# A change to a kernel

A Trainium2 kernel in raw Bass. Each change is traced through the code before it is run; then its result is given, and at the end why.

## The inputs

From the reference program:

~~~python
D_MODEL = 1024
BATCH = 1
SEQ = 512
DEPTH = 1
CHUNK = 64
BAND_PREV = 8
BAND = (BAND_PREV + 1) * CHUNK
REL_CLIP = 256
N_REL = REL_CLIP + CHUNK
W_A = D_MODEL // 2
HEAD_A = 64
H_A = W_A // HEAD_A
W_B = D_MODEL // 2
HEAD_B = 64
H_B = W_B // HEAD_B
DECAY_LORA = 64
A_LORA = 64
GATE_LORA = 128
D_FF = 4 * D_MODEL
ATT_COLS = 3 * W_A
RWKV_COLS = 3 * W_B + DECAY_LORA + A_LORA + GATE_LORA
GATE_COLS = 2 * D_MODEL
IN_COLS = ATT_COLS + RWKV_COLS + GATE_COLS
RMS_EPS = 1e-6
GN_EPS = HEAD_B * 1e-5
NEG_INF = -1e30
DEPTH_2 = 2
N_EVEN = (DEPTH_2 + 1) // 2
N_ODD = DEPTH_2 // 2
MIX_WIDTH = D_MODEL
HALF = MIX_WIDTH // 2
ML_HEADS = 4
ML_HD = HALF // ML_HEADS
ML_CHUNK = 64
FOX_HEADS = 8
FOX_HD = HALF // FOX_HEADS
FOX_QBLOCK = 128
SSM_HEADDIM = 64
SSM_HEADS = HALF // SSM_HEADDIM
SSM_GROUPS = 2
SSM_HPG = SSM_HEADS // SSM_GROUPS
SSM_STATE = 128
SSM_CONV = 4
SSM_CHUNK = 128
SSM_CONV_CH = HALF + 2 * SSM_GROUPS * SSM_STATE
POOL_WINDOWS = (2, 4, 8, 16)
FFN_CONV = 3
def setup_inputs(seed=0):
    out = dict(first_inputs(seed))
    for name, value in second_inputs(seed + 1).items():
        if name != "x":
            out[name + "_2"] = value
    return out
def setup_inputs(seed=0):
    import zlib
    import numpy as np
    out = dict(_drawn_inputs(seed))
    spreads = {}
    factors = {'ev_ml_norm_2': 8.0,
     'od_conv_b_2': 8.0,
     'od_d_skip_2': 8.0,
     'od_ssm_norm_2': 8.0,
     'od_pool_b_2': 8.0,
     'od_pool_scale_2': 2.824,
     'ffn_conv_b_2': 6.562}
    for name, (base, spread) in spreads.items():
        noise = np.random.default_rng([zlib.crc32(name.encode()), seed]).standard_normal(out[name].shape)
        drawn = base * np.exp(spread * noise) if base else spread * noise
        out[name] = __import__('jax').numpy.asarray(drawn.astype(out[name].dtype))
    for name, factor in factors.items():
        out[name] = (out[name] * factor).astype(out[name].dtype)
    return out
~~~

## The kernel

This version passes the check below. Parts that the changes do not touch are left out, as marked.

~~~python
from contextlib import ExitStack
import numpy as np
import concourse.bass as bass
from concourse import mybir
F32 = mybir.dt.float32
F32R = mybir.dt.float32r
BF16 = mybir.dt.bfloat16
I32 = mybir.dt.int32
ALU = mybir.AluOpType
ACT = mybir.ActivationFunctionType
AX_X = mybir.AxisListType.X
P = 128
T = 512
NT = T // P
D = 1024
KD = D // P
HALF = D // 2
KH = HALF // P
HEADS = 8
HD = 64
ML_HEADS = 4
# ... lines 22 to 24 left out
FF1 = 4096 // P
FF2 = 2816 // P
NEG = -1e30
RMS_EPS = 1e-6
LN_EPS = 1e-5
GN_EPS = HD * 1e-5
# ... lines 31 to 46 left out
AT_FIRST, APART = 3, 2
UNIT = 8
RING = 3
SPLIT = 3
# ... lines 51 to 67 left out
    at, out = 0, {}
# ... lines 69 to 74 left out
        self.sem, self.base = sem, 0
    def at(self, n):
        return self.base + n
    def close(self, n):
        self.base += n
class Chain:
    def __init__(self, sem):
        self.sem, self.n = sem, 0
    def mark(self, ins):
        self.n += 1
        ins.then_inc(self.sem, 1)
        return self.n
    def link(self, eng, ins):
        eng.wait_ge(self.sem, self.mark(ins))
class Weights:
# ... lines 90 to 100 left out
    def free(self, ins, signal=None, n=0):
# ... lines 102 to 117 left out
    def round_high(self, act, scalar, upto=None):
        while self.highs < (self.ahead() if upto is None else min(self.ahead(), upto)):
            u = self.highs
            act.wait_ge(self.landed[u % RING], 16 * (u // RING + 1))
            if u >= SPLIT:
                act.wait_ge(*self.release[u - SPLIT])
            scalar.activation(self.split[:, u % SPLIT, 0, :], self.raw[:, u % RING, :],
                              ACT.Copy).then_inc(self.high_done, 1)
            self.highs += 1
# ... lines 127 to 134 left out
class Before:
    def __init__(self, pe, act, dve, pool, high, ready, counts, order=tuple(range(KD))):
        self.order = order
        self.pe, self.act, self.dve, self.pool, self.counts = pe, act, dve, pool, counts
        self.high, self.ready = high, ready
    def count(self, signal):
        return sum(n for sig, n in self.counts if sig is signal)
    def close(self):
        for signal, n in self.counts:
            signal.close(n)
def network(nc, x_t, vectors, constants, rel_rev, stream, bias_line, bias_rows, gate_rows, out_t):
    n_units = stream.shape[0]
    ctx = ExitStack()
    with ctx:
# ... lines 149 to 155 left out
        xs = sb("x_split", [P, 2, KD, T], F32R)
# ... lines 157 to 164 left out
        hidden1 = split_over("hidden1_split", 0, FF1 // 2)
# ... lines 166 to 176 left out
        col = sb("col", [P, 128])
# ... lines 178 to 181 left out
        ps = ctx.enter_context(nc.psum_tensor("ps", [P, 8, T], F32))
        def v(name, i=0, n=1, rows=P):
            a = vec_cols[name][0] + i
            return vec[0:rows, a:a + n]
# ... lines 186 to 188 left out
        ident = c("ident")
        eps_of = {RMS_EPS: c("eps", 0, 1), LN_EPS: c("eps", 1, 1), GN_EPS: c("eps", 2, 1)}
        one = ones[:, 0:1]
        dve_chain = Chain(sem("dve_chain"))
        act_chain = Chain(sem("act_chain"))
        pool_chain = Chain(sem("pool_chain"))
# ... lines 195 to 198 left out
        wts = Weights(raw_units, split_units, [sem(f"unit_landed_{i}") for i in range(RING)], sem("unit_high"),
                      sem("unit_low"), sem("unit_used"), stream, n_units)
        tile_ready = Signal(sem("tile_ready"))
        tile_read = Signal(sem("tile_read"))
        read_act = Signal(sem("tile_read_act"))
        act_out = Signal(sem("act_out"))
        act_out2 = Signal(sem("act_out2"))
        dve_out = Signal(sem("dve_out"))
        dve_out2 = Signal(sem("dve_out2"))
        dve_out3 = Signal(sem("dve_out3"))
        high_out = Signal(sem("high_out"))
        low_out = Signal(sem("low_out"))
# ... lines 211 to 218 left out
        norm_pe = Signal(sem("norm_pe"))
        norm_act = Signal(sem("norm_act"))
        norm_dve = Signal(sem("norm_dve"))
        norm_pool = Signal(sem("norm_pool"))
        norm_high = Signal(sem("norm_high"))
        norm_low = Signal(sem("norm_low"))
        norm_low2 = Signal(sem("norm_low2"))
        side_pe, side_act, side_dve = Signal(sem("side_pe")), Signal(sem("side_act")), Signal(sem("side_dve"))
        V, S, TE, G = nc.vector, nc.scalar, nc.tensor, nc.gpsimd
        def bank(b, a=0, n=T, rows=slice(0, P)):
            return ps[rows, b, a:a + n]
        def tok(k, c0, n=P):
            return slice(c0 * P, c0 * P + n)
        def half(hh):
            return slice(HD * (hh % 2), HD * (hh % 2) + HD)
        def split_product(pe, out, n_k, rhs, signal, n, ready=None, shift=None):
            for k in range(n_k):
                if ready is not None:
                    ready(pe, k)
                high, low = wts.take(pe)
                last = k == n_k - 1
                TE.matmul(out, high, rhs(0, k), start=(k == 0), stop=False)
                TE.matmul(out, high, rhs(1, k), start=False, stop=False)
                ins = TE.matmul(out, low, rhs(0, k), start=False, stop=last and shift is None)
                wts.free(ins, signal if last else None, n)
            if shift is not None:
                ins = shift(pe, out)
            ins.then_inc(signal.sem, 1)
        def first_products(pe, rhs, before):
# ... lines 248 to 250 left out
            def high_part(m, i):
# ... lines 252 to 254 left out
                high, low = weights(m, k)
                TE.matmul(bank(m), high, rhs(0, k), start=(i == 0), stop=False)
                TE.matmul(bank(m), low, rhs(0, k), start=False, stop=False)
            def low_part(m, i):
                k = before.order[i]
                high, _ = weights(m, k)
                return TE.matmul(bank(m), high, rhs(1, k), start=False, stop=(i == UNIT - 1))
            for i in range(UNIT - APART):
                before.high(pe, before.order[i])
                for m in range(AT_FIRST):
                    high_part(m, i)
                before.ready(pe, before.order[i])
                for m in range(AT_FIRST):
                    low_part(m, i)
            for m in range(AT_FIRST):
                for i in range(UNIT - APART, UNIT):
                    if m == 0:
                        before.high(pe, before.order[i])
                    high_part(m, i)
                    if m == 0:
                        before.ready(pe, before.order[i])
                    ins = low_part(m, i)
# ... lines 277 to 283 stand in the diff
                if beside is not None:
                    beside(pe, 1)
            for m in range(0 if before is None else AT_FIRST, n_tiles):
                if m >= 4:
# ... lines 288 to 294 stand in the diff
            u0 = wts.lows
            @block.sync
            def _(sp):
                wts.load(sp)
            @block.gpsimd
            def _(pool):
                if before is not None:
                    wts.subtract_low(pool, G, u0 + 1)
                    before.pool(pool)
                wts.subtract_low(pool, G)
            if act:
                @block.scalar
                def _(a):
                    wts.round_high(a, S)
        def of(t):
            return lambda half, k: t[:, half, k, :]
        def nothing(engine):
            pass
        def xt(t):
            return x[:, t, :]
        def wt(a):
            return lambda t: w[:, a + t, :]
        SQ_SUM, X_SUM, SQ, NEG_MEAN = 46, 47, 48, 45
        LAST_SQ = SQ + (KD - 1) % 2
        FACTOR, MEAN, SUMS = 7, 6, 5
        def column_sums(pe, b, a, tiles):
            for i in range(NT):
                for j, tile in enumerate(tiles):
                    ins = TE.matmul(bank(b, a + i, 1), tile[:, tok(0, i)], one, start=(j == 0),
                                    stop=(j == len(tiles) - 1))
            ins.then_inc(norm_pe.sem, 1)
        def spread_columns(pe, b, at):
            for i in range(NT):
                ins = TE.matmul(bank(b, i * P, P), col[:, at + i:at + i + 1].to_broadcast([P, P]), ident,
                                start=True, stop=True)
            ins.then_inc(norm_pe.sem, 1)
        def factor_pe(pe, squares, dve_n=1):
            column_sums(pe, SUMS, 4, squares)
            pe.wait_ge(norm_dve.sem, norm_dve.at(dve_n))
            spread_columns(pe, FACTOR, 8)
        def factor_act(act, n_pe, eps, mean_of=D):
            act.wait_ge(norm_pe.sem, norm_pe.at(n_pe))
            S.activation(col[:, 8:12], bank(SUMS, 4, 4), ACT.Sqrt, scale=1.0 / mean_of,
                         bias=eps_of[eps]).then_inc(norm_act.sem, 1)
        def factor_dve(dve, n_act):
            dve.wait_ge(norm_act.sem, norm_act.at(n_act))
            V.reciprocal(col[:, 8:12], col[:, 8:12]).then_inc(norm_dve.sem, 1)
        def root_after_linear(act, eps, n_dve):
            act.wait_ge(norm_dve.sem, norm_dve.at(n_dve))
            S.activation(col[:, 8:12], col[:, 4:8], ACT.Sqrt, bias=eps_of[eps]).then_inc(norm_act.sem, 1)
        def squares_after_linear(pe):
            pe.wait_ge(norm_dve.sem, norm_dve.at(0))
            column_sums(pe, SUMS, 4, (w[:, SQ_SUM, :],))
            pe.wait_ge(norm_act.sem, norm_act.at(0))
            column_sums(pe, FACTOR, 4, (w[:, LAST_SQ, :],))
            pe.wait_ge(norm_dve.sem, norm_dve.at(2))
            spread_columns(pe, FACTOR, 8)
        def mean_square_dve(dve):
            square = col[:, 4:8]
            dve.wait_ge(norm_pe.sem, norm_pe.at(1))
            dve_chain.link(dve, V.tensor_scalar(square, bank(SUMS, 4, 4), 1.0 / D, None, ALU.mult))
            dve.wait_ge(norm_pe.sem, norm_pe.at(2))
# ... lines 357 to 359 left out
        def in_pairs(dve, first, second):
            marks = []
            for t in range(KD + 1):
                if t < KD:
                    marks.append(dve_chain.mark(first(t)))
                if t >= 1:
                    dve.wait_ge(dve_chain.sem, marks[t - 1])
                    second(t - 1)
        def subtract_low(eng, src, t, sig):
            eng.tensor_tensor(xs[:, 1, t, :], src, xs[:, 0, t, :].bitcast(F32), ALU.subtract).then_inc(sig.sem, 1)
        def scale_dve(dve, gain, tmp, n_pe):
            def low(t):
                dve.wait_ge(norm_high.sem, norm_high.at(t + 1))
                subtract_low(V, w[:, tmp + t, :], t, norm_low)
            dve.wait_ge(norm_pe.sem, norm_pe.at(n_pe))
            for t in range(KD):
                V.scalar_tensor_tensor(w[:, tmp + t, :], xt(t), v(gain, t), bank(FACTOR), ALU.mult,
                                       ALU.mult).then_inc(norm_dve.sem, 1)
                if t % 2 == 0 and t:
                    low(t - 1)
            low(KD - 1)
        def scale_act(act, tmp, n_dve):
            for t in range(KD):
                act.wait_ge(norm_dve.sem, norm_dve.at(n_dve + t + 1))
                S.activation(xs[:, 0, t, :], w[:, tmp + t, :], ACT.Copy).then_inc(norm_high.sem, 1)
        def scale_pool(pool, tmp):
            for t in range(0, KD, 2):
                pool.wait_ge(norm_high.sem, norm_high.at(t + 1))
                subtract_low(G, w[:, tmp + t, :], t, norm_low2)
        def high_scaled(pe, t):
            pe.wait_ge(norm_high.sem, norm_high.at(t + 1))
        def ready_scaled(pe, t):
            if t:
                pe.wait_ge(norm_low.sem, norm_low.at((t + 1) // 2))
            pe.wait_ge(norm_low2.sem, norm_low2.at(t // 2 + 1))
        def first_norm():
            SQS, SUM, TMP = 30, 38, 40
            def pe(p):
                p.wait_ge(con_landed, 16)
                p.wait_ge(norm_act.sem, norm_act.at(KD))
                p.wait_ge(norm_dve.sem, norm_dve.at(1))
                factor_pe(p, (w[:, SUM, :], w[:, SQS + KD - 1, :]), dve_n=2)
            def act(a):
                for t in range(KD):
                    if t % 2 == 0:
                        a.wait_ge(x_landed[t // 2], 16)
                    S.activation(w[:, SQS + t, :], xt(t), ACT.Square).then_inc(norm_act.sem, 1)
                a.wait_ge(con_landed, 16)
                factor_act(a, 1, RMS_EPS)
                wts.round_high(a, S, 2)
                scale_act(a, TMP, 2)
            def dve(d):
                for t in range(1, KD - 1):
                    d.wait_ge(norm_act.sem, norm_act.at(t + 1))
                    ins = V.tensor_tensor(w[:, SUM, :], w[:, SQS if t == 1 else SUM, :], w[:, SQS + t, :], ALU.add)
                    if t < KD - 2:
                        dve_chain.link(d, ins)
                ins.then_inc(norm_dve.sem, 1)
                factor_dve(d, KD + 1)
                d.wait_ge(vec_landed, 16)
                scale_dve(d, "pre_mix_g", TMP, 2)
            return Before(pe=pe, act=act, dve=dve, pool=lambda p: scale_pool(p, TMP), high=high_scaled,
                          ready=ready_scaled,
                          counts=((norm_pe, 2), (norm_act, KD + 1), (norm_dve, 2 + KD), (norm_high, KD),
                                  (norm_low, KD // 2), (norm_low2, KD // 2)))
        def add_normed(y0, gain):
            def scaled(t):
                return V.scalar_tensor_tensor(w[:, y0 + t, :], w[:, y0 + t, :], v(gain, t), bank(FACTOR), ALU.mult,
                                              ALU.mult)
            def added(t):
# ... lines 430 to 466 stand in the diff
                root_after_linear(a, RMS_EPS, 1)
                for t in range(KD):
                    a.wait_ge(norm_dve.sem, norm_dve.at(t + 3))
                    S.activation(xs[:, 0, t, :], xt(t), ACT.Copy).then_inc(norm_high.sem, 1)
            def dve(d):
                mean_square_dve(d)
                d.wait_ge(norm_pe.sem, norm_pe.at(3))
                in_pairs(d, scaled, added)
            def pool(p):
                for t in range(KD):
                    p.wait_ge(norm_high.sem, norm_high.at(t + 1))
                    subtract_low(G, xt(t), t, norm_low2)
            return Before(pe=squares_after_linear, act=act, dve=dve, pool=pool, high=high_scaled,
                          ready=lambda p, t: p.wait_ge(norm_low2.sem, norm_low2.at(t + 1)),
                          counts=((norm_pe, 3), (norm_act, 1), (norm_dve, KD + 2), (norm_high, KD), (norm_low2, KD)))
        def layer_norm(name, layer, split=True):
            def pe(p):
                p.wait_ge(norm_dve.sem, norm_dve.at(-1))
                column_sums(p, SUMS, 4, (w[:, SQ_SUM, :],))
                p.wait_ge(norm_dve.sem, norm_dve.at(0))
                column_sums(p, MEAN, 4, (w[:, X_SUM, :],))
                p.wait_ge(norm_act.sem, norm_act.at(0))
                column_sums(p, FACTOR, 4, (w[:, LAST_SQ, :],))
                p.wait_ge(norm_dve.sem, norm_dve.at(1))
                spread_columns(p, MEAN, 0)
                p.wait_ge(norm_dve.sem, norm_dve.at(3))
                spread_columns(p, FACTOR, 8)
            def act(a):
                root_after_linear(a, LN_EPS, 2)
                for t in range(KD):
                    b = v(name + "_b", KD * layer + t)
                    a.wait_ge(norm_dve.sem, norm_dve.at(t + 4))
                    if split:
                        S.activation(xs[:, 0, t, :], xt(t), ACT.Identity, bias=b).then_inc(norm_high.sem, 1)
                    S.activation(xt(t), xt(t), ACT.Identity, bias=b).then_inc(norm_act.sem, 1)
            def dve(d):
                mean, var = col[:, 0:4], col[:, 4:8]
# ... lines 504 to 510 stand in the diff
                V.tensor_scalar(var, var, 0.0, None, ALU.max).then_inc(norm_dve.sem, 1)
                factor_dve(d, 1)
                def centred(t):
                    if t == 0:
                        d.wait_ge(norm_pe.sem, norm_pe.at(4))
                    return V.tensor_tensor(xt(t), xt(t), bank(MEAN), ALU.add)
                def scaled(t):
                    if t == 0:
                        d.wait_ge(norm_pe.sem, norm_pe.at(5))
                    V.scalar_tensor_tensor(xt(t), xt(t), v(name + "_g", KD * layer + t), bank(FACTOR), ALU.mult,
                                           ALU.mult).then_inc(norm_dve.sem, 1)
                in_pairs(d, centred, scaled)
            def pool(p):
                for t in range(KD):
                    p.wait_ge(norm_act.sem, norm_act.at(t + 2))
                    p.wait_ge(norm_high.sem, norm_high.at(t + 1))
                    subtract_low(G, xt(t), t, norm_low2)
            counts = ((norm_pe, 5), (norm_act, 1 + KD), (norm_dve, 3 + KD))
            return Before(pe=pe, act=act, dve=dve, pool=pool, high=high_scaled,
                          ready=lambda p, t: p.wait_ge(norm_low2.sem, norm_low2.at(t + 1)),
                          counts=counts + ((norm_high, KD), (norm_low2, KD)) if split else counts)
        def ssm_norm():
            SQS = 28
            dst = odd_split
            def pe(p):
                p.wait_ge(norm_act.sem, norm_act.at(4))
                factor_pe(p, [w[:, SQS + t, :] for t in range(4)])
            def act(a):
                def high(t):
                    S.activation(dst[:, 0, t, :], w[:, YS + t, :], ACT.Copy).then_inc(norm_high.sem, 1)
                for t in range(4):
                    a.wait_ge(dve_out2.sem, dve_out2.at(t + 1))
                    S.activation(w[:, SQS + t, :], w[:, YS + t, :], ACT.Square).then_inc(norm_act.sem, 1)
                high(4)
                high(5)
# ... lines 546 to 551 left out
            def dve(d):
                def low(t, n):
                    d.wait_ge(norm_high.sem, norm_high.at(n))
                    V.tensor_tensor(dst[:, 1, t, :], w[:, YS + t, :], dst[:, 0, t, :].bitcast(F32),
                                    ALU.subtract).then_inc(norm_low.sem, 1)
# ... lines 557 to 559 left out
                d.wait_ge(norm_pe.sem, norm_pe.at(2))
# ... lines 561 to 569 left out
            def high_ready(p, t):
                p.wait_ge(norm_high.sem, norm_high.at(place(t)))
            def ready(p, t):
                p.wait_ge(norm_low.sem, norm_low.at(place(t)))
            return Before(pe=pe, act=act, dve=dve, pool=nothing, high=high_ready, ready=ready,
                          order=(4, 5, 6, 7, 0, 1, 2, 3),
                          counts=((norm_pe, 2), (norm_act, 5), (norm_dve, 5), (norm_high, KD), (norm_low, KD),
                                  (dve_out2, 4)))
        def to_token_major(jobs, read, scaled=None):
            n_banks = 4 * len(jobs)
            @block.tensor
            def _(pe):
                pe.wait_ge(read.sem, read.at(0))
# ... lines 583 to 638 left out
        def stage_qkv():
# ... lines 640 to 663 left out
            def _(act):
                before.act(act)
                for m in range(12):
                    wts.round_high(act, S, m + SPLIT)
                    act.wait_ge(tile_ready.sem, tile_ready.at(m + 1))
                    S.activation(w[:, Q1 + m, :], bank(m % 4), ACT.Copy,
                                 scale=HD ** -0.5 if m < 4 else 1.0).then_inc(read_act.sem, 1)
# ... lines 671 to 696 left out
        def stage_band():
# ... lines 698 to 702 left out
            sums, negs = col[:, 64:96], col[:, 96:128]
            u0 = wts.block // UNIT
# ... lines 705 to 720 left out
            def _(pe):
# ... lines 722 to 762 left out
                def dense(first, last):
                    for b, k in steps[first:last]:
# ... lines 765 to 773 left out
                        high, low = wts.take(pe)
# ... lines 775 to 840 left out
            def _(act):
# ... lines 842 to 848 left out
                def copy(p):
# ... lines 850 to 891 left out
        def stage_rwkv_in():
            raw = w[:, EE:EE + 3, :].rearrange("p a t -> p (a t)")
            pads = [raw[:, 0:T + 1], raw[:, T + 8:2 * T + 9]]
            u0 = wts.block // UNIT
# ... lines 896 to 1382 left out
        def stage_merge():
            GA, MG = 24, 28
            SQS = 38
# ... lines 1386 to 1412 left out
            def norm_spread(pe):
                pe.wait_ge(norm_dve.sem, norm_dve.at(5))
                for t in range(4):
                    for i in range(NT):
                        for h in range(2):
                            at = 8 * t + 2 * i + h
                            ins = TE.matmul(bank(4 + t, i * P, P, half(h)), norms[:, at:at + 1].to_broadcast([P, HD]),
                                            ident, start=True, stop=True)
# ... lines 1421 to 1424 left out
            u0 = wts.block // UNIT
# ... lines 1426 to 1454 left out
            def _(act):
# ... lines 1456 to 1465 left out
                S.activation(norms, bank(4, 0, 32), ACT.Sqrt, scale=1.0 / HD,
                             bias=eps_of[GN_EPS]).then_inc(norm_act.sem, 1)
# ... lines 1468 to 1471 left out
                for kind, m in merge_order():
                    if kind == "gate":
                        for j in range(2):
                            slot = 2 * (m % 2) + j
                            if (m, j) in EARLY_GATES:
                                act.wait_ge(gate_landed[slot], 16 * loads_of[m, j])
                                S.activation(w[:, GA + slot, :], w[:, GA + slot, :], ACT.Sigmoid,
                                             bias=v("gate_bias", 8 * j + m)).then_inc(read_act.sem, 1)
# ... lines 1480 to 1547 left out
        def stage_linear(n_k, src, mode, out=None, sums=None, before=None, prior=tile_read, scaled=False,
                         ready=split_ready):
            centre = sums == "both"
            out = xt if mode == "residual" else out
            block0, u0 = wts.block, wts.highs
# ... lines 1553 to 1557 left out
            def _(pe):
                def first_mean(p):
                    p.wait_ge(tile_read.sem, tile_read.at(1))
                    TE.matmul(bank(FACTOR), w[:, NEG_MEAN, 0:P], xt(0), start=True,
                              stop=True).then_inc(norm_pe.sem, 1)
# ... lines 1563 to 1565 left out
                def shift(p, out):
                    p.wait_ge(side_act.sem, side_act.at(1))
                    return TE.matmul(out, mean_weights[:, :], first_high[:, 0, :], start=False, stop=True)
                for m in range(0 if before is None else AT_FIRST, KD):
                    if m == (2 if before is None else AT_FIRST) and centre:
                        if scaled:
                            TE.matmul(bank(FACTOR), mean_weights[:, :], first_high[:, 0, :], start=True,
                                      stop=True).then_inc(norm_pe.sem, 1)
# ... lines 1574 to 1577 left out
                    else:
                        pe.wait_ge(prior.sem, prior.at(m - 3))
# ... lines 1580 to 1583 left out
            def _(act):
# ... lines 1585 to 1587 left out
                for m in range(KD):
                    wts.round_high(act, S, (block0 + (m + 1) * n_k) // UNIT + SPLIT)
                    if m == 0 and scaled:
                        act.wait_ge(dve_out2.sem, dve_out2.at(1))
                        act.wait_ge(tile_read.sem, tile_read.at(1))
                        S.activation(first_high[:, 0, :], xt(0), ACT.Copy).then_inc(side_act.sem, 1)
                    for t in () if sums is None or m == 0 else (0, 1) if m == 1 else (m,):
# ... lines 1595 to 1600 left out
                        S.activation(w[:, SQ + t % 2, :], out(t), ACT.Square).then_inc(norm_act.sem, 1)
            @block.vector
            def _(dve):
                def add_square(k):
                    dve.wait_ge(norm_act.sem, norm_act.at(act0 + k + 1))
                    a = w[:, SQ if k == 1 else SQ_SUM, :]
                    V.tensor_tensor(w[:, SQ_SUM, :], a, w[:, SQ + k % 2, :], ALU.add).then_inc(norm_dve.sem, 1)
# ... lines 1608 to 1614 left out
                for m in range(KD):
# ... lines 1616 to 1625 left out
                    else:
                        ins = V.tensor_tensor(out(m), out(m), bank(m % 4), ALU.add)
                    ins.then_inc(tile_read.sem, 1)
                    if centre and m == 0:
                        dve.wait_ge(norm_pe.sem, norm_pe.at(pe0 + 1))
                        V.tensor_tensor(xt(0), xt(0), bank(FACTOR), ALU.add).then_inc(norm_dve.sem, 1)
                    if centre and m >= 1:
# ... lines 1633 to 1635 left out
                        ins = V.tensor_tensor(w[:, X_SUM, :], xt(0) if m == 1 else w[:, X_SUM, :], xt(m), ALU.add)
                        if m < KD - 1:
                            dve_chain.link(dve, ins)
                        else:
                            ins.then_inc(norm_dve.sem, 1)
            if before is None and ready is split_ready:
                low_out.close(n_k)
            tile_ready.close(KD)
            tile_read.close(KD)
            if sums is not None:
                norm_act.close(KD)
                norm_dve.close(KD - 2 + 2 * shift)
            if centre:
                norm_pe.close(1)
            if scaled:
                side_act.close(1)
# ... lines 1652 to 1697 stand in the diff
        HM, HF2 = 0, 16
        EVEN_SCALE = {0: float(P) ** -0.5, 4: HD ** -0.5}
        def even_tile(m, b):
            return V.tensor_scalar(w[:, m, :], bank(b), v("ev_b", m), EVEN_SCALE.get(m // 4, 1.0), ALU.add, ALU.mult)
        def stage_even_in():
            u0 = wts.block // UNIT
            n_jobs = len(EVEN_FIRST)
            before = post_ffn()
            GATES = 36
            rows = ((0, 4, "ev_bi"), (4, 4, "ev_bf"), (8, 8, "ev_bff"))
            def row(i, n=8):
                return w[0:n, ROWS + i, :]
            def gates_pe(pe, m):
                if m == 1:
                    for k in range(KD):
                        ins = TE.matmul(ps[0:16, 4, :], v("ev_gates", 16 * k, 16), xt(k), start=(k == 0),
                                        stop=(k == KD - 1))
                    ins.then_inc(side_pe.sem, 1)
                elif m == 3:
                    pe.wait_ge(side_dve.sem, side_dve.at(1))
                    for j, (first, n, _) in enumerate(rows):
                        ins = TE.matmul(ps[0:n, 4 + j, :], c("ident", first, n, rows=16), w[0:16, GATES, :],
                                        start=True, stop=True)
                    ins.then_inc(side_pe.sem, 1)
                elif m == 10:
                    pe.wait_ge(side_dve.sem, side_dve.at(4))
# ... lines 1724 to 1726 left out
                    ins.then_inc(side_pe.sem, 1)
            def gates_act(act, m):
                if m == 5:
                    for j, n in ((1, 4), (2, 8)):
                        tmp = row(j + 3, n)
                        act.wait_ge(side_dve.sem, side_dve.at(j + 1))
                        act_chain.link(act, S.activation(tmp, tmp, ACT.Exp, scale=-1.0))
                        S.activation(tmp, tmp, ACT.Ln, bias=ones[0:n, 0:1]).then_inc(side_act.sem, 1)
            def gates_dve(dve, m):
                if m == 2:
                    dve.wait_ge(side_pe.sem, side_pe.at(1))
                    V.tensor_copy(w[0:16, GATES, :], ps[0:16, 4, :]).then_inc(side_dve.sem, 1)
                elif m == 4:
                    dve.wait_ge(side_pe.sem, side_pe.at(2))
                    for j, (_, n, b) in enumerate(rows):
                        dve_chain.link(dve, V.tensor_scalar(row(j, n), ps[0:n, 4 + j, :], v(b, rows=n), None, ALU.add))
                    for j, n in ((1, 4), (2, 8)):
                        dve_chain.link(dve, V.tensor_scalar(row(j + 3, n), row(j, n), -1.0, None, ALU.mult))
                        V.tensor_tensor(row(j + 3, n), row(j, n), row(j + 3, n), ALU.max).then_inc(side_dve.sem, 1)
                elif m in (5, 6):
                    j, n = m - 4, (4, 8)[m - 5]
                    z, tmp, out = row(j, n), row(j + 3, n), row(j + 5, n)
                    dve.wait_ge(side_act.sem, side_act.at(j))
# ... lines 1750 to 1752 left out
                if m == 6:
                    V.tensor_tensor(row(0, 4), row(0, 4), row(1, 4), ALU.subtract).then_inc(side_dve.sem, 1)
                    dve_chain.link(dve, V.tensor_scalar(row(3), row(2), -1.0, None, ALU.mult))
                    dve_chain.link(dve, V.memset(w[:, ML_PARTS:ML_PARTS + 2, :], 0.0))
                    dve.wait_ge(side_dve.sem, side_dve.at(4))
# ... lines 1758 to 1761 left out
                elif m == 14:
                    dve.wait_ge(side_pe.sem, side_pe.at(3))
# ... lines 1764 to 1808 left out
        def stage_even_mix():
# ... lines 1810 to 1816 left out
            sums, negs, lows = (col[:, a:a + 32] for a in (64, 96, 48))
            u0 = wts.block // UNIT
# ... lines 1819 to 1853 left out
            def _(pe):
# ... lines 1855 to 1934 left out
                def dense(first, last):
                    for b, k in steps[first:last]:
# ... lines 1937 to 1944 left out
                        n_k = KD if kind == "tile" else KH
                        high, low = wts.take(pe)
# ... lines 1947 to 1987 left out
            def _(dve):
# ... lines 1989 to 2019 left out
                def centre(i):
                    s = ml_cols(sums, i)
                    out, vals = by_head(divided[i % 2]), by_head(value_bank(i))
                    mean, var = col[:, 4:4 + ML_HEADS], col[:, 8:8 + ML_HEADS]
# ... lines 2024 to 2103 left out
            def _(act):
                def pair_exps(p):
                    if p >= 2:
                        act.wait_ge(pe_out.sem, pe_out.at(2 * p - 2))
                    for hh in range(2):
                        at = 2 * p + hh
                        act.wait_ge(dve_out.sem, dve_out.at(at + 1))
                        S.activation(forget_e[p % 2][hh][:, 0:width(p)], bank(SCORE + hh, 0, width(p)), ACT.Exp,
                                     bias=negs[:, at:at + 1], accum_out=sums[:, at:at + 1]).then_inc(act_out.sem, 1)
# ... lines 2113 to 2119 left out
                def exps(n):
# ... lines 2121 to 2123 left out
                    S.activation(e[n % 2][:, 0:width(n)], bank(SCORE + n % 2, 0, width(n)), ACT.Exp,
                                 bias=negs[:, n:n + 1]).then_inc(act_out.sem, 1)
                def copy(n):
# ... lines 2127 to 2133 left out
                def root(i):
                    act.wait_ge(var_out.sem, var_out.at(i + 1))
                    S.activation(col[:, 12:12 + ML_HEADS], col[:, 8:8 + ML_HEADS], ACT.Sqrt, scale=1.0 / P,
                                 bias=eps_of[LN_EPS]).then_inc(side_act.sem, 1)
# ... lines 2138 to 2212 left out
        def stage_conv_ffn_up(layer):
            y0 = 2 * FF2
            u0 = wts.block // UNIT
# ... lines 2216 to 2224 left out
            def _(act):
# ... lines 2226 to 2233 left out
                for m in range(2 * FF2):
# ... lines 2235 to 2238 left out
                    S.activation(w[:, y0 + m % 4, :], bank(m % 4), ACT.Identity, scale=taps(m)[2],
                                 bias=v("ffn_b", layer * 44 + (m % 2) * FF2 + m // 2)).then_inc(act_out.sem, 1)
# ... lines 2241 to 2277 left out
        def stage_odd_in():
            y0 = 46
            u0 = wts.block // UNIT
# ... lines 2281 to 2351 left out
            def _(act):
                wts.round_high(act, S, u0 + SPLIT)
                before.act(act)
                for n, m in enumerate(ODD_ORDER):
# ... lines 2356 to 2360 left out
                    if m >= 4:
                        act.wait_ge(tile_ready.sem, tile_ready.at(n + 1))
                        S.activation(w[:, m, :], bank(n % 4), ACT.Identity, scale=v("conv_w", 24 + m - 4),
                                     bias=v("conv_b", m - 4)).then_inc(act_out.sem, 1)
# ... lines 2365 to 2403 left out
        def stage_ssd():
# ... lines 2405 to 2409 left out
            def _(pe):
                def decay(n):
# ... lines 2412 to 2419 left out
                    if n >= 2:
                        pe.wait_ge(act_out.sem, act_out.at(n - 1))
# ... lines 2422 to 2440 left out
            def _(act):
                for n, (g, j, hh) in enumerate(items):
# ... lines 2443 to 2446 left out
                    S.activation(e[n % 2][:, 0:wd], bank(2 + n % 2, 0, wd), ACT.Exp).then_inc(act_out.sem, 1)
            @block.vector
            def _(dve):
                for n, (g, j, hh) in enumerate(items):
                    wd = T - j * P
                    dve.wait_ge(act_out.sem, act_out.at(n + 1))
# ... lines 2453 to 2466 left out
        def stage_last():
# ... lines 2468 to 2476 left out
                last.dve(dve)
            @block.sync
            def _(sp):
                for t in range(KD):
                    sp.wait_ge(norm_act.sem, norm_act.at(t + 2))
                    sp.dma_start(out_t[t * P:(t + 1) * P], x[:, t, :]).then_inc(dma_out.sem, 16)
                sp.wait_ge(dma_out.sem, dma_out.at(16 * KD))
            last.close()
            dma_out.close(16 * KD)
        steps = [
            ("inputs", stage_inputs),
            ("qkv", stage_qkv),
            ("band", stage_band),
            ("rwkv_in", stage_rwkv_in),
            ("rwkv_chunks", stage_rwkv_chunks),
# ... lines 2492 to 2500 stand in the diff
                                              ready=lambda pe, k: pe.wait_ge(norm_low.sem, norm_low.at(0)))),
            ("ffn_up_0", lambda: stage_conv_ffn_up(0)),
            ("ffn_down_0", lambda: stage_linear(FF2, of(hidden2), "residual", sums="both")),
            ("odd_in", stage_odd_in),
            ("x_tok", lambda: to_token_major([(XS, XTK)], tile_read, scaled=lambda i: col[:, 16 + 8 * i:24 + 8 * i])),
            ("ssd", stage_ssd),
            ("odd_out", lambda: stage_linear(KD, of(odd_split), "residual", sums="both",
                                             before=ssm_norm())),
            ("ffn_up_1", lambda: stage_conv_ffn_up(1)),
            ("ffn_down_1", lambda: stage_linear(FF2, of(hidden2), "residual", sums="both")),
            ("last", stage_last),
        ]
        with nc.Block() as block:
            for _, run in steps:
# ... lines 2515 to 2547 left out
        at, k = cols[name]
# ... lines 2549 to 2587 left out
        at, k = cols[name]
# ... lines 2589 to 2626 left out
~~~

## The check

Each version is built for the chip and then run in the instruction-level simulator with its race detector on. The run must end, and the outputs must be finite and agree with the reference within bounds. A version can fail by a data race, a semaphore race, a deadlock, NaN or inf, wrong values, a read of memory that it has not written, or a refusal by the build. The simulator fills memory that was never written with NaN and refuses most reads of bytes that still belong to an earlier tile. The race detector takes semaphore waits and drains, with what follows from them, as order. Queue order serves between TensorE's matmuls and transposes, except in the row-tile case below; on another engine it does not order a compute instruction's write after an earlier compute instruction's read, whatever the distance. It also counts as data races, when nothing orders them, two engines on one PSUM bank and 32-partition quadrant, reads included; two matmuls from different row tiles of one tiling mode into one bank and quadrant; and two Pool instructions in which different Q7 cores both read or both write the same 16 partitions, the cores being counted from each operand's start partition. A wait on an engine's compute instruction covers its earlier compute instructions. Most reads of SBUF or PSUM bytes last written under another tensor's name are refused, padding included.

## Change 1, to the kernel above

~~~diff
--- before.py
+++ after.py
@@ -277,7 +277,7 @@
                 wts.block += UNIT
                 wts.free(ins, tile_ready, m + 1)
                 ins.then_inc(tile_ready.sem, 1)
-        def product(pe, n_tiles, n_k, rhs, read, before=None, beside=None, prior=None):
+        def product(pe, n_tiles, n_k, rhs, read, before=None, beside=None, prior=None, late=None):
             if before is not None:
                 before.pe(pe)
                 first_products(pe, rhs, before)
@@ -288,7 +288,7 @@
                     pe.wait_ge(read.sem, read.at(m - 3))
                 elif prior is not None:
                     pe.wait_ge(prior.sem, prior.at(m - 3))
-                split_product(pe, bank(m % 4), n_k, rhs, tile_ready, m + 1)
+                split_product(pe, bank(m % 4), n_k, rhs, tile_ready, m + 1, late if m == AT_FIRST else None)
                 if beside is not None:
                     beside(pe, m)
         def weight_programs(block, act=True, before=None):
@@ -430,37 +430,32 @@
                 V.tensor_tensor(xt(t), xt(t), w[:, y0 + t, :], ALU.add).then_inc(norm_dve.sem, 1)
             return scaled, added
         def post_mix_pre_ffn():
-            SQS, SUM, TMP = 8, 16, 20
             scaled, added = add_normed(0, "post_mix_g")
-            def pe(p):
-                squares_after_linear(p)
-                p.wait_ge(norm_act.sem, norm_act.at(1 + KD))
-                p.wait_ge(norm_pool.sem, norm_pool.at(1))
-                factor_pe(p, (w[:, SUM, :], w[:, SQS + KD - 2, :], w[:, SQS + KD - 1, :]), dve_n=KD + 3)
             def act(a):
                 root_after_linear(a, RMS_EPS, 1)
                 for t in range(KD):
                     a.wait_ge(norm_dve.sem, norm_dve.at(t + 3))
-                    S.activation(w[:, SQS + t, :], xt(t), ACT.Square).then_inc(norm_act.sem, 1)
-                factor_act(a, 4, RMS_EPS)
-                scale_act(a, TMP, KD + 3)
+                    S.activation(xs[:, 0, t, :], xt(t), ACT.Identity, scale=v("pre_ffn_g", t)).then_inc(norm_high.sem, 1)
+                    S.activation(w[:, FFN_SQUARES + t, :], xt(t), ACT.Square).then_inc(norm_act.sem, 1)
             def dve(d):
                 mean_square_dve(d)
                 d.wait_ge(norm_pe.sem, norm_pe.at(3))
-                in_pairs(d, scaled, added)
-                factor_dve(d, KD + 2)
-                scale_dve(d, "pre_ffn_g", TMP, 5)
-            def pool(p):
-                for t in range(1, KD - 2):
-                    p.wait_ge(norm_act.sem, norm_act.at(t + 2))
-                    ins = G.tensor_tensor(w[:, SUM, :], w[:, SQS if t == 1 else SUM, :], w[:, SQS + t, :], ALU.add)
-                    if t < KD - 3:
-                        pool_chain.link(p, ins)
-                ins.then_inc(norm_pool.sem, 1)
-                scale_pool(p, TMP)
-            return Before(pe=pe, act=act, dve=dve, pool=pool, high=high_scaled, ready=ready_scaled,
-                          counts=((norm_pe, 5), (norm_act, KD + 2), (norm_dve, 2 * KD + 3), (norm_pool, 1),
-                                  (norm_high, KD), (norm_low, KD // 2), (norm_low2, KD // 2)))
+                marks = []
+                for t in range(KD + 2):
+                    if t < KD:
+                        marks.append(dve_chain.mark(scaled(t)))
+                    if 1 <= t <= KD:
+                        d.wait_ge(dve_chain.sem, marks[t - 1])
+                        added(t - 1)
+                    if t >= 2:
+                        d.wait_ge(norm_high.sem, norm_high.at(t - 1))
+                        V.scalar_tensor_tensor(xs[:, 1, t - 2, :], xt(t - 2), v("pre_ffn_g", t - 2),
+                                               xs[:, 0, t - 2, :].bitcast(F32), ALU.mult, ALU.subtract
+                                               ).then_inc(norm_low.sem, 1)
+            return Before(pe=squares_after_linear, act=act, dve=dve, pool=nothing, high=high_scaled,
+                          ready=lambda p, t: p.wait_ge(norm_low.sem, norm_low.at(t + 1)),
+                          counts=((norm_pe, 3), (norm_act, KD + 1), (norm_dve, KD + 2), (norm_high, KD),
+                                  (norm_low, KD)))
         def post_ffn():
             scaled, added = add_normed(36, "post_ffn_g")
             def act(a):
@@ -504,7 +499,7 @@
                 d.wait_ge(norm_pe.sem, norm_pe.at(2))
                 V.tensor_scalar(mean, bank(MEAN, 4, 4), -1.0 / D, None, ALU.mult).then_inc(norm_dve.sem, 1)
                 d.wait_ge(norm_dve.sem, norm_dve.at(1))
-                dve_chain.link(d, V.tensor_tensor(var, mean, mean, ALU.mult))
+                dve_chain.link(d, V.scalar_tensor_tensor(var, bank(MEAN, 4, 4), -1.0 / D, mean, ALU.mult, ALU.mult))
                 dve_chain.link(d, V.scalar_tensor_tensor(var, bank(SUMS, 4, 4), 1.0 / D, var, ALU.mult, ALU.subtract))
                 d.wait_ge(norm_pe.sem, norm_pe.at(3))
                 dve_chain.link(d, V.scalar_tensor_tensor(var, bank(FACTOR, 4, 4), 1.0 / D, var, ALU.mult, ALU.add))
@@ -1652,46 +1647,81 @@
                 dve_out2.close(1)
             if before is not None:
                 before.close()
+        FFN_SQUARES, FFN_FACTOR = 8, 44
         def stage_relu2_up(before=None, prior=None):
             n_tiles = FF1 // 2
             RL, SQ = 32, 34
             u0 = wts.block // UNIT
+            factor = w[:, FFN_FACTOR, :]
+            LATE = KD - 2
+            def factor_sums(pe, k):
+                if k == LATE:
+                    pe.wait_ge(side_dve.sem, side_dve.at(1))
+                    for i in range(NT):
+                        ins = TE.matmul(bank(SUMS, i, 1), w[:, FFN_SQUARES, tok(0, i)], one, start=True, stop=True)
+                    ins.then_inc(side_pe.sem, 1)
             @block.tensor
             def _(pe):
-                product(pe, n_tiles, KD, of(xs), read_act, before, prior=prior)
+                def factor_spread(p, m):
+                    if m == AT_FIRST:
+                        p.wait_ge(side_dve.sem, side_dve.at(2))
+                        for i in range(NT):
+                            ins = TE.matmul(bank(MEAN, i * P, P), col[:, 8 + i:9 + i].to_broadcast([P, P]), ident,
+                                            start=True, stop=True)
+                        ins.then_inc(side_pe.sem, 1)
+                if before is None:
+                    product(pe, n_tiles, KD, of(xs), tile_read, prior=prior)
+                else:
+                    product(pe, n_tiles, KD, of(xs), tile_read, before, factor_spread, late=factor_sums)
             weight_programs(block, act=False, before=before)
             @block.scalar
             def _(act):
-                def high(m):
-                    act.wait_ge(dve_out.sem, dve_out.at(m + 1))
-                    S.activation(hidden1[:, 0, m, :], w[:, SQ + m % 2, :], ACT.Copy).then_inc(high_out.sem, 1)
                 if before is not None:
                     wts.round_high(act, S, u0 + SPLIT)
                     before.act(act)
+                    wts.round_high(act, S, u0 + 1 + SPLIT)
+                    act.wait_ge(side_pe.sem, side_pe.at(1))
+                    S.activation(col[:, 8:12], bank(SUMS, 0, 4), ACT.Sqrt, scale=1.0 / D,
+                                 bias=eps_of[RMS_EPS]).then_inc(side_act.sem, 1)
                 for m in range(n_tiles):
                     wts.round_high(act, S, u0 + m + SPLIT)
-                    act.wait_ge(tile_ready.sem, tile_ready.at(m + 1))
+                    act.wait_ge(tile_read.sem, tile_read.at(m + 1))
                     if m >= 2:
-                        act.wait_ge(dve_out.sem, dve_out.at(m - 1))
-                    S.activation(w[:, RL + m % 2, :], bank(m % 4), ACT.Relu).then_inc(read_act.sem, 1)
-                    high(m)
+                        act.wait_ge(low_out.sem, low_out.at(m - 1))
+                    S.activation(w[:, SQ + m % 2, :], w[:, RL + m % 2, :], ACT.Square).then_inc(act_out.sem, 1)
+                    act.wait_ge(act_out.sem, act_out.at(m + 1))
+                    S.activation(hidden1[:, 0, m, :], w[:, SQ + m % 2, :], ACT.Copy).then_inc(high_out.sem, 1)
             @block.vector
             def _(dve):
                 if before is not None:
                     before.dve(dve)
+                    for t in range(1, KD):
+                        dve.wait_ge(norm_act.sem, norm_act.at(t + 2))
+                        ins = V.tensor_tensor(w[:, FFN_SQUARES, :], w[:, FFN_SQUARES, :], w[:, FFN_SQUARES + t, :],
+                                              ALU.add)
+                        if t < KD - 1:
+                            dve_chain.link(dve, ins)
+                    ins.then_inc(side_dve.sem, 1)
+                    dve.wait_ge(side_act.sem, side_act.at(1))
+                    V.reciprocal(col[:, 8:12], col[:, 8:12]).then_inc(side_dve.sem, 1)
+                    dve.wait_ge(side_pe.sem, side_pe.at(2))
+                    dve_chain.link(dve, V.tensor_copy(factor, bank(MEAN)))
                 for m in range(n_tiles):
                     r, q = w[:, RL + m % 2, :], w[:, SQ + m % 2, :]
-                    dve.wait_ge(read_act.sem, read_act.at(m + 1))
-                    V.tensor_tensor(q, r, r, ALU.mult).then_inc(dve_out.sem, 1)
+                    dve.wait_ge(tile_ready.sem, tile_ready.at(m + 1))
+                    V.scalar_tensor_tensor(r, bank(m % 4), 0.0, factor, ALU.max, ALU.mult).then_inc(tile_read.sem, 1)
                     dve.wait_ge(high_out.sem, high_out.at(m + 1))
                     V.tensor_tensor(hidden1[:, 1, m, :], q, hidden1[:, 0, m, :].bitcast(F32),
                                     ALU.subtract).then_inc(low_out.sem, 1)
                     dve.wait_ge(low_out.sem, low_out.at(m + 1))
             tile_ready.close(n_tiles)
-            read_act.close(n_tiles)
-            dve_out.close(n_tiles)
+            tile_read.close(n_tiles)
+            act_out.close(n_tiles)
             high_out.close(n_tiles)
             if before is not None:
+                side_pe.close(2)
+                side_act.close(1)
+                side_dve.close(2)
                 before.close()
         ROWS = 28
         ML_PARTS, FORGET_PARTS = ROWS + 4, ROWS + 5
@@ -2492,9 +2522,9 @@
             ("merge", stage_merge),
             ("w_out", lambda: stage_linear(KD, of(merged_split), "copy", wt(0), sums="squares", prior=read_act)),
             ("up_a", lambda: stage_relu2_up(post_mix_pre_ffn())),
-            ("down_a", lambda: stage_linear(FF1 // 2, of(hidden1), "copy", wt(36), prior=read_act)),
+            ("down_a", lambda: stage_linear(FF1 // 2, of(hidden1), "copy", wt(36))),
             ("up_b", lambda: stage_relu2_up(prior=tile_read)),
-            ("down_b", lambda: stage_linear(FF1 // 2, of(hidden1), "add", wt(36), sums="squares", prior=read_act)),
+            ("down_b", lambda: stage_linear(FF1 // 2, of(hidden1), "add", wt(36), sums="squares")),
             ("even_in", stage_even_in),
             ("even_mix", stage_even_mix),
             ("even_out", lambda: stage_linear(KH, mlstm_half, "residual", sums="both", scaled=True,
~~~

### Trace

1. Hunks in order.
- `product` gains `late`, and passes it as `ready` of `split_product` only at m == 3.
- `post_mix_pre_ffn`: ACT writes `xs[:,0]` as x*gain and squares into w[8..15]. DVE writes `xs[:,1]`. The Pool sum, `factor_pe` and the scaling are gone. Counts become norm_pe 3, norm_act 9, norm_dve 10, norm_high 8, norm_low 8.
- `layer_norm`: the first `var` instruction now takes `bank(MEAN, 4, 4)` (bank 6) instead of `mean` twice.
- `stage_relu2_up`: factor in w[44], sums in bank 5 columns 0..3, spread in bank 6, signals side_pe, side_act, side_dve, tile_read, act_out. Relu moves to DVE and Square to ACT.
- The steps list drops `prior=read_act` from both downs.

2. Counts in the new `post_mix_pre_ffn`. `root_after_linear` gives norm_act 1, and square t gives t+2, so 9 in all. `added(t)` gives norm_dve t+3, so 10. DVE's low part at loop t=2 waits norm_high.at(1), which is high 0. At t=5 it waits at(4), high 3, and at t=9 it waits at(8), high 7. High t follows norm_dve.at(t+3), so reading `xt(t)` follows its add. `(x*g) - high` has the right sign, and its operands are all in SBUF. PE waits norm_low.at(t+1), which DVE alone increments. These agree.

3. Are `xs` and w[8..15] still being read when ACT writes them? ACT's first write waits norm_dve.at(3). That add follows DVE's wait on norm_pe.at(3), and that PE instruction follows all of w_out's matmuls on PE. No open PE reader of these bytes remains.

4. Factor values. DVE at t=1 waits norm_act.at(3), square 1. At t=7 it waits at(9), square 7. The adds are chained, and the last one gives side_dve 1. PE at m=3, k=6 waits for that, sums w[8] into bank 5 and gives side_pe 1. ACT takes sqrt(sum/D + eps) and gives side_act 1. The reciprocal gives side_dve 2. PE spreads into bank 6 after m=3 and gives side_pe 2. DVE copies bank 6 to w[44] with a link. The factor is positive, so relu(u)*f squared is the wanted value.

5. Could this chain deadlock over weights? PE's m=3 needs unit u0+3. ACT rounds it in `round_high(act, S, u0 + 1 + SPLIT)`, before waiting side_pe.at(1). That rounding waits for unit u0's release, which is tile 0 of `first_products`. Tile 0 needs only norm_high and norm_low, both produced earlier. DVE's wait for side_pe.at(2) needs m=3 only, and m=4 needs tile_read.at(1), which follows the copy. No cycle appears. The body of `ahead()` is left out.

6. Main loop. At m=0 DVE waits tile_ready 1, reads bank 0 as its only PSUM input, writes w[32] and gives tile_read 1. ACT squares into w[34], waits act_out 1, and copies to hidden1. DVE waits high_out 1, subtracts, and waits low_out 1. At m=2 ACT waits low_out.at(1). That covers DVE's read of w[34] and, through high_out 1, ACT's own Copy read. DVE's rewrite of w[32] follows high_out 1, which covers Square 0. At m=15 the same holds with low_out 14. Slot reuse is ordered.

7. Handover. tile_read closes at 16. down_a at m=0 waits tile_read.at(-3), which is tile 12, the last user of bank 0. At m=3 at(0) is tile 15. up_b with `prior=tile_read` reads the same way after down_a's 8. w[44] survives: down_a writes w[36..43], down_b's sums use w[46], w[48] and w[49], and hidden1 from tile 0 spans w[0..31]. The factor is still under `w` for up_b.

8. `layer_norm`, DVE side:
`V.tensor_scalar(mean, bank(MEAN, 4, 4), -1.0 / D, None, ALU.mult).then_inc(norm_dve.sem, 1)`, then `d.wait_ge(norm_dve.sem, norm_dve.at(1))`, then the new `V.scalar_tensor_tensor(var, bank(MEAN, 4, 4), -1.0 / D, mean, ...)`. The value is (-s/D)*(-s/D), the squared mean, so the arithmetic is right. One PSUM input is legal.
Who writes bank 6 next? On PE: `p.wait_ge(norm_dve.sem, norm_dve.at(1))` followed by `spread_columns(p, MEAN, 0)`. That writes `bank(6, i*128, 128)` for i = 0..3 over all 128 partitions. The i=0 matmul covers columns 4..7, exactly what DVE reads.

9. Does anything else hold PE back? Its earlier waits are norm_dve.at(-1), norm_dve.at(0) and norm_act.at(0), all from before this point. norm_dve.at(1) is raised by the `mean` instruction, ahead of the new read. The next norm_dve increment comes at the `ALU.max` instruction (at(2)), after the read, and PE waits for at(3) only before the FACTOR spread. In the other direction, DVE's next PE wait is norm_pe.at(3), the FACTOR column sums, issued before the spread. norm_pe.at(4) is waited only in `centred`, after the read. So the read and the MEAN spread are both released by norm_dve.at(1), with no edge either way.
Before the change this instruction read only `mean` in SBUF, which PE also only reads, so that signal was enough then. Now it fires one bank-6 read too early.

10. Is it only a same-bank matter? It is both: the bytes overlap, and it is two engines on one bank and quadrant. The Trainium skill's PSUM page says a TensorE write and a VectorE read on one bank × quadrant at once is a collision that the hardware does not arbitrate. The norm after a "both"-sums linear uses this code in the later stages, its `pe` and `dve` both printed here.

11. Weighing. The relu2 rewrite closes in its waits, counts and values. The `layer_norm` read of bank 6 is unordered with the PE spread on every schedule, and the detector counts missing order. The forecast is a data race on PSUM bank 6 in the first layer norm reached.

Verdict before the run: it fails with a data race (chance of passing: 4 in 100).

### Result

The version failed with a data race.

~~~text
PsumBankConflict: PSUM bank conflict (core 0): PE WRITE(ps) and the earlier DVE READ(ps) both use PSUM bank 6, partitions 0-31, and nothing orders them: the earlier instruction is DVE instruction #1007 and engine PE is only synchronized with DVE instructions through #1006.
Prior Instruction I-13358 : DVE TensorScalarPtr wait:S[norm_dve]>=60 out=[dt.float32@col_set+4:[[128, 128], [1, 4]]] in=[dt.float32@ps_set+3076:[[4096, 128], [1, 4]], -0.0009765625, dt.float32@col_set:[[128, 128], [1, 4]]] op0=AluOpType.mult reverse0=False op1=AluOpType.mult reverse1=False apply_transpose=False is_tensor_scalar_addr=False is_scalar_tensor_tensor=True is_tensor_tensor_scan=False negate_second_output=False  update:S[dve_chain]++1
Current Instruction I-11608 :  PE Matmult wait:S[norm_dve]>=60 out=[dt.float32@ps_set+3072:[[4096, 128], [1, 128]]] in=[dt.float32@con_set:[[1539, 128], [1, 128]], dt.float32@col_set:[[128, 128], [0, 128]]] start_tensor_calc=True stop_tensor_calc=True tile_size=(128, 128) tile_position=(0, 0) 
~~~

## Trying a fix

Steps 8 and 9 found this. DVE #1007 (I-13358) is the new `var` read, from `ps_set+3076`; #1006 is the `mean` instruction. PE's I-11608, writing from `ps_set+3072`, waits for the same norm_dve 60. Squaring `mean` from SBUF removes the late bank-6 read without changing counts.

~~~diff
--- before.py
+++ after.py
@@ -500,5 +500,5 @@
                 V.tensor_scalar(mean, bank(MEAN, 4, 4), -1.0 / D, None, ALU.mult).then_inc(norm_dve.sem, 1)
                 d.wait_ge(norm_dve.sem, norm_dve.at(1))
-                dve_chain.link(d, V.scalar_tensor_tensor(var, bank(MEAN, 4, 4), -1.0 / D, mean, ALU.mult, ALU.mult))
+                dve_chain.link(d, V.tensor_tensor(var, mean, mean, ALU.mult))
                 dve_chain.link(d, V.scalar_tensor_tensor(var, bank(SUMS, 4, 4), 1.0 / D, var, ALU.mult, ALU.subtract))
                 d.wait_ge(norm_pe.sem, norm_pe.at(3))
~~~

The last DVE read of bank 6 before the spread is now the `mean` instruction, which itself raises norm_dve.at(1), so PE's wait covers it. `var` still gets the squared mean, and PE only reads `mean` alongside. No signal count or space changes. The rest of the change, the deferred factor in `stage_relu2_up` included, stays. What remains is a later race or a value fault that the stop concealed, which the printed waits and arithmetic make unlikely. Chance of passing: 94 in 100.

The patched version passed the check.

The run confirms that squaring `mean` from SBUF cures the race with no order added, and that the check finds no later fault; the patched version was not run on a chip. It gives up the `layer_norm` line of the change and keeps the rest. To keep the line too, the `mean` instruction could be linked through `dve_chain`, with the new read raising the `norm_dve` count that PE waits for. DVE's `d.wait_ge(norm_dve.sem, norm_dve.at(1))` would then have to stand after that read, or DVE would wait for its own later instruction. This form was not run.

## Why change 1 failed

The deciding rule stands in the check and in the Trainium skill's PSUM page: a TensorE write and a VectorE read on one bank and quadrant need an order. Before the change the last bank 6 read ahead of the spread was the instruction that raised the signal.

By that page a chip does not arbitrate an overlap. It raises `PSUM_COLLISION` and reads may return wrong data. The spread could also overwrite the sums first. So the failed version could give wrong values on a chip; it was not run there.

The trace in hindsight. The forecast of the trace was right. Steps 8 and 9 decided it, and they hold.

Step 7 rested on left-out lines: `split_over` is not printed, so "hidden1 from tile 0 spans w[0..31]" is likely, not shown. Step 5 says that tile 0 needs only `norm_high` and `norm_low`, which is too narrow: `first_products` also takes the high and low weights of its three tiles. Step 5 left `ahead()` unseen and did not follow the Pool's `subtract_low`, whose body is also left out. Step 3 considered only PE readers of w[8..15].

The patched version keeps the whole relu2 rewrite, so these doubts are settled for the check, but not for a chip.

To carry over. When an operand is changed from an SBUF copy back to the PSUM source, check that what another engine waits for before it next touches that bank and quadrant comes after the new last read. A signal raised by that instruction, or by a later compute instruction of its engine, serves; one raised by the instruction before it does not.
